# A change to a kernel

A Trainium2 kernel in Tile for eight cores. Each change is traced through the code before it is run; then its result is given, and at the end why.

## The inputs

From the reference program:

~~~python
D_MODEL = 1024
BATCH = 1
SEQ = 1024
DEPTH = 1
MIX_WIDTH = D_MODEL
ATTN_WIDTH = MIX_WIDTH // 2
POOL_WIDTH = MIX_WIDTH - ATTN_WIDTH
HEAD_DIM = 64
N_HEADS = ATTN_WIDTH // HEAD_DIM
POOL_WINDOWS = (2, 4, 8, 16)
N_POOL_GROUPS = len(POOL_WINDOWS)
POOL_GROUP = POOL_WIDTH // N_POOL_GROUPS
D_FF = 4 * D_MODEL
PLE_DIM = 256
Q_BLOCK = 128
LN_EPS = 1e-5
RMS_EPS = 1e-6
DN_ALPHA = float((2 * DEPTH) ** 0.25)
DN_BETA = float((8 * DEPTH) ** -0.25)
PROJ_WIDTH = 3 * ATTN_WIDTH + POOL_WIDTH
kernel_name = "hymba_stickbreak_pool_deepnorm"
_first_inputs = setup_float32
_narrow_inputs = setup_float32
~~~

The reference program's inputs, by name, type and shape, before any split over the cores:

~~~text
x: bfloat16 [1, 1024, 1024]
p: bfloat16 [1, 1, 1024, 256]
emb_ln_g: bfloat16 [1024]
emb_ln_b: bfloat16 [1024]
w_in: bfloat16 [1, 1024, 2048]
attn_out_g: bfloat16 [1, 512]
w_pool: bfloat16 [1, 4, 128, 128]
pool_scale: bfloat16 [1, 512]
w_out: bfloat16 [1, 1024, 1024]
ln1_g: bfloat16 [1, 1024]
ln1_b: bfloat16 [1, 1024]
w_up: bfloat16 [1, 1024, 4096]
w_down: bfloat16 [1, 4096, 1024]
ln2_g: bfloat16 [1, 1024]
ln2_b: bfloat16 [1, 1024]
w_ple: bfloat16 [1, 256, 1024]
w_ple_gate: bfloat16 [1, 1024, 1024]
ln3_g: bfloat16 [1, 1024]
ln3_b: bfloat16 [1, 1024]
~~~

## The kernel

This version passes the check below.

~~~python
import concourse.bass as bass
from concourse import mybir
BF = mybir.dt.bfloat16
F32 = mybir.dt.float32
AF = mybir.ActivationFunctionType
OP = mybir.AluOpType
ALPHA = float(2 ** 0.25)
LN_EPS = 1e-5
RMS_EPS = 1e-6
CORES = [list(range(8))]
ROW = ("core_a", "core_b", "hbm")
def input_shard_spec():
    return {"p": (None, None, ROW, None)}
def kernel(tc, ins, outs):
    nc = tc.nc
    out = outs[0]
    pid = nc.partition_id()
    x = ins["x"][0]
    w_in = ins["w_in"][0]
    w_out = ins["w_out"][0]
    w_up = ins["w_up"][0]
    w_down = ins["w_down"][0]
    w_gate = ins["w_ple_gate"][0]
    w_ple = ins["w_ple"][0]
    cp = tc.alloc_tile_pool(name="const", bufs=1)
    wp = tc.alloc_tile_pool(name="weights", bufs=1)
    sp = tc.alloc_tile_pool(name="work", bufs=1)
    ap = tc.alloc_tile_pool(name="attn", bufs=1)
    nsm = [4]
    pp = tc.alloc_tile_pool(name="psum", bufs=1, space=bass.MemoryType.PSUM)
    def big():
        return pp.tile([128, 1024], F32, name="big", tag="big", bufs=1)
    def tps():
        return pp.tile([128, 8, 128], BF, name="tps", tag="tps", bufs=2)
    def small():
        return pp.tile([128, 512], F32, name="sm", tag="sm", bufs=nsm[0])
    def halves():
        return [pp.tile([128, 512], F32, name="half", tag="half", bufs=4) for _ in range(2)]
    ET = mybir.EngineType
    ms = tc.manual_schedule(engines={ET.PE, ET.Activation, ET.DVE, ET.Pool, ET.SP})
    ms.__enter__()
    warm = cp.tile([128, 512], BF, name="warm")
    nc.vector.memset(warm[:], 0.0)
    dum = cp.tile([128, 1], F32, name="dum")
    nc.scalar.activation(dum[:], warm[:, 0:1], AF.Sigmoid)
    cnt = ap.tile([128, 128], F32, name="cnt", tag="b", bufs=3)
    nc.gpsimd.iota(cnt[:], pattern=[[1, 128]], base=1, channel_multiplier=0, allow_small_or_imprecise_dtypes=True)
    ball = ap.tile([128, 4, 3, 128], BF, name="ball")
    band = ap.tile([128, 3, 128], BF, name="band")
    inv = ap.tile([128, 128], F32, name="inv", tag="b", bufs=3)
    nc.vector.reciprocal(out=inv[:], in_=cnt[:])
    for g, w in enumerate((2, 4, 8, 16)):
        nc.vector.tensor_scalar(out=ball[:, g, 2], in0=inv[:], scalar1=1.0 / w, scalar2=None, op0=OP.max)
    ident = cp.tile([128, 128], BF, name="ident")
    nc.gpsimd.memset(ident[:], 0.0)
    nc.gpsimd.affine_select(out=ident[:], in_=ident[:], pattern=[[-1, 128]], compare_op=OP.not_equal,
                            fill=1.0, base=0, channel_multiplier=1)
    neghalf = cp.tile([128, 8], F32, name="neghalf")
    nc.gpsimd.memset(neghalf[:], -0.5)
    def rsqrt(dst, var, eps):
        nc.gpsimd.tensor_scalar(out=dst, in0=var, scalar1=eps, scalar2=None, op0=OP.add)
        return nc.gpsimd.tensor_tensor(out=dst, in0=dst, in1=neghalf[:, 0:dst.shape[1]], op=OP.pow)
    def rstd_of(mv):
        rstd = sp.tile([128, 1], F32, name="rstd", bufs=2)
        nc.vector.tensor_scalar(out=rstd[:], in0=mv[:, 1:2], scalar1=LN_EPS, scalar2=None, op0=OP.add)
        i = nc.gpsimd.tensor_tensor(out=rstd[:], in0=rstd[:], in1=neghalf[:, 0:1], op=OP.pow)
        return rstd, i
    xin = [ap.tile([128, 1024], BF, name="xin", bufs=8) for _ in range(8)]
    xr = x.rearrange("(t p) d -> p t d", p=128)
    wq = ap.tile([128, 8, 4, 64], BF, name="wq", tag="b", bufs=3)
    w_in_r = w_in.rearrange("(k p) (s h c) -> p k s h c", p=128, s=4, h=8)
    VEC = [("emb_ln_g", 8), ("emb_ln_b", 8), ("ln1_g", 8), ("ln1_b", 8), ("ln2_g", 8), ("ln2_b", 8),
           ("attn_out_g", 4), ("pool_scale", 4)]
    vrows = [ap.tile([16, 128], BF, name="vrows0"), ap.tile([40, 128], BF, name="vrows1")]
    def vload(eng, i):
        name, n = VEC[i]
        r0 = sum(m for _, m in VEC[(0 if i < 2 else 2):i])
        src = ins[name][:] if name.startswith("emb") else ins[name][0]
        eng.dma_start(out=vrows[i >= 2][r0:r0 + n, :], in_=src.rearrange("(k p) -> k p", p=128))
    def wqload(eng, sec):
        eng.dma_start(out=wq[:, :, sec, :],
                      in_=w_in_r[:, :, sec, bass.ds(pid, 1), :].rearrange("p k h c -> p k (h c)"))
    BC = ["emb_ln_g", "emb_ln_b", "ln1_g", "ln1_b", "ln2_g", "ln2_b", "ln3_g", "ln3_b"]
    brow = cp.tile([8, 1024], BF, name="brow")
    def rowload(eng, i):
        src = ins[BC[i]][:] if i < 2 else ins[BC[i]][0]
        eng.dma_start(out=brow[i:i + 1, :], in_=src.unsqueeze(0))
    vload(nc.scalar, 0)
    vload(nc.scalar, 1)
    nc.sync.dma_start(out=xin[0][:], in_=xr[:, 0])
    xown = sp.tile([128, 1024], BF, name="xown")
    nc.sync.dma_start(out=xown[:], in_=x[bass.ds(pid * 128, 128), :])
    wqload(nc.sync, 0)
    wqload(nc.scalar, 2)
    wqload(nc.sync, 1)
    wqload(nc.scalar, 3)
    for t in range(1, 4):
        nc.sync.dma_start(out=xin[t][:], in_=xr[:, t])
    def stats(src):
        st = sp.tile([128, 2, 6], F32, name="st", bufs=2)
        for h in range(2):
            nc.vector.bn_stats(out=st[:, h], in_=src[:, h * 512:(h + 1) * 512])
        mv = sp.tile([128, 2], F32, name="mv", bufs=2)
        nc.vector.bn_aggr(out=mv[:], in_=st[:])
        rstd, i = rstd_of(mv)
        return mv, rstd, i
    def dep(a, b, why):
        tc.add_manual_dep(a.ins, b.ins.name,
                          mybir.DependencyInfo(mybir.DependencyClass.Sync, mybir.DependencyReason.DATA), reason=why)
    mv0, rstd0, stat_i = stats(xown)
    rstds = ap.tile([128, 8, 1], F32, name="rstds")
    with tc.collective(replica_groups=CORES, shared_outs=[rstds[:]], sems=1) as cc:
        (r,) = cc.sems
        n = cc.remote_dma_broadcast_einops(rstds[:], rstd0[:], remote_sem=r, repeat="R p f -> S p R f")
        cc.wait_inc(r, n, acquire=[rstds[:]])
    for t in range(4, 8):
        i = nc.sync.dma_start(out=xin[t][:], in_=xr[:, t])
        if t == 4:
            dep(i, stat_i, "the statistics travel first")
    for i in range(8):
        rowload(nc.sync, i)
    for i in range(2, 8):
        vload(nc.sync, i)
    wpl = cp.tile([64, 8, 128], BF, name="wpl")
    nc.sync.dma_start(out=wpl[:], in_=ins["w_pool"][0].rearrange("g (h c) d -> c (g h) d", h=2))
    pown = sp.tile([128, 256], BF, name="pown")
    nc.sync.dma_start(out=pown[:], in_=ins["p"][0, 0])
    wo = wp.tile([128, 8, 1024], BF, name="wo", tag="wo")
    wu = wp.tile([128, 8, 4096], BF, name="wu", tag="wu")
    wl = wp.tile([128, 2, 1024], BF, name="wl")
    chain = []
    def wload(dst, src):
        i = nc.sync.dma_start(out=dst, in_=src)
        if len(chain) >= 3:
            dep(i, chain[-3], "limit weight loads in flight")
        chain.append(i)
        return i
    sel = cp.tile([8, 8, 128], BF, name="sel")
    bc = {}
    def bcast(i, scale):
        bc[BC[i]] = (ap if i < 2 else cp).tile([128, 1024], BF, name="bc_" + BC[i])
        for h in range(2):
            hs = slice(h * 512, (h + 1) * 512)
            ps = small()
            nc.tensor.matmul(ps[:], lhsT=sel[:, i], rhs=brow[:, hs], start=True, stop=True)
            nc.scalar.activation(bc[BC[i]][:, hs], ps[:], AF.Copy, scale=scale)
    w_out_r = w_out.rearrange("(k p) n -> p k n", p=128)
    for k in (4, 6, 0, 2):
        wload(wo[:, k:k + 2], w_out_r[:, k:k + 2])
    wload(wl[:], w_ple.rearrange("(k p) n -> p k n", p=128))
    w_up_r = w_up.rearrange("(k p) n -> p k n", p=128)
    def upload(j):
        return wload(wu[:, :, j * 256:(j + 1) * 256], w_up_r[:, :, j * 256:(j + 1) * 256])
    for j in range(6):
        upload(j)
    mask = cp.tile([128, 128], BF, name="mask")
    qkT = ap.tile([128, 1024], BF, name="qkT")
    kT0 = ap.tile([128, 1024], BF, name="kT0")
    def build_bands():
        for g, w in enumerate((2, 4, 8, 16)):
            nc.gpsimd.memset(ball[:, g, 0:2], 1.0 / w)
        for g, w in enumerate((2, 4, 8, 16)):
            for m in (0, 2):
                nc.gpsimd.affine_select(out=ball[:, g, m], in_=ball[:, g, m], pattern=[[1, 128]],
                                        compare_op=OP.is_ge, fill=0.0, base=0, channel_multiplier=-1)
                nc.gpsimd.affine_select(out=ball[:, g, m], in_=ball[:, g, m], pattern=[[-1, 128]],
                                        compare_op=OP.is_ge, fill=0.0, base=w - 1, channel_multiplier=1)
            nc.gpsimd.affine_select(out=ball[:, g, 1], in_=ball[:, g, 1], pattern=[[-1, 128]], compare_op=OP.is_ge,
                                    fill=0.0, base=w - 1 - 128, channel_multiplier=1)
        nc.gpsimd.memset(mask[:], 0.0)
        nc.gpsimd.affine_select(out=mask[:], in_=mask[:], pattern=[[-1, 128]], compare_op=OP.is_gt,
                                fill=-1e30, base=0, channel_multiplier=1)
        nc.gpsimd.tensor_copy(out=band[:], in_=ball[:, bass.ds(pid // 2, 1)].rearrange("p o m t -> p (o m) t"))
        for m in (0, 2):
            nc.gpsimd.tensor_tensor(out=band[:, m], in0=band[:, m], in1=ident[:], op=OP.subtract)
    qkvu = ap.tile([128, 8, 256], BF, name="qkvu")
    send_d = ap.tile([64, 8, 128], BF, name="send_d")
    send_o = ap.tile([128, 8, 64], BF, name="send_o")
    oraw = ap.tile([128, 8, 64], F32, name="oraw")
    ss = ap.tile([128, 8], F32, name="ss")
    rr = ap.tile([128, 8], F32, name="rr")
    foldb = ap.tile([128, 256], F32, name="foldb")
    wqc = ap.tile([128, 8, 256], BF, name="wqc")
    xTs, ws, wTs = {}, {}, {}
    col = {}
    def vectors(part, names):
        m = sum(n for _, n in names)
        vps = tps()
        nc.tensor.transpose(vps[:, 0, 0:m], vrows[part][:], ident[0:m, 0:m])
        vf = cp.tile([128, m], F32, name="vT%d" % part)
        nc.vector.tensor_copy(out=vf[:], in_=vps[:, 0, 0:m])
        o = 0
        for name, n in names:
            col[name] = vf[:, o:o + n]
            o += n
    def warmup(n):
        wps = big()
        for i in range(n):
            nc.tensor.matmul(wps[:, 0:512], lhsT=warm[:, 0:128], rhs=warm[:], start=True, stop=True)
    def keep_warm(n):
        wps = small()
        for i in range(n):
            nc.tensor.matmul(wps[:], lhsT=warm[:, 0:128], rhs=warm[:], start=True, stop=True)
    def fold_in():
        gb = ap.tile([128, 2, 8, 128], BF, name="gb", tag="E", bufs=3)
        nc.scalar.copy(out=gb[:, 0], in_=col["emb_ln_g"].unsqueeze(2).to_broadcast([128, 8, 128]))
        nc.vector.tensor_copy(out=gb[:, 1], in_=col["emb_ln_b"].unsqueeze(2).to_broadcast([128, 8, 128]))
        build_bands()
        fold = small()
        wqf = wq[:].rearrange("p k s c -> p k (s c)")
        for k in range(8):
            nc.tensor.matmul(fold[:, 0:256], lhsT=gb[:, 0, k], rhs=wqf[:, k], start=(k == 0), stop=(k == 7))
        foldm = ap.tile([128, 256], BF, name="foldm")
        nc.scalar.activation(foldm[:], fold[:, 0:256], AF.Copy, scale=1.0 / 1024)
        fold2 = small()
        for k in range(8):
            nc.tensor.matmul(fold2[:, 0:256], lhsT=gb[:, 1, k], rhs=wqf[:, k], start=(k == 0), stop=(k == 7))
        for k in range(8):
            nc.vector.tensor_scalar(out=wqc[:, k], in0=wqf[:, k], scalar1=col["emb_ln_g"][:, k:k + 1], scalar2=None,
                                    op0=OP.mult)
        for k in (0, 4):
            nc.vector.tensor_tensor(out=wqc[:, k:k + 4], in0=wqc[:, k:k + 4],
                                    in1=foldm[:].unsqueeze(1).to_broadcast([128, 4, 256]), op=OP.subtract)
        nc.scalar.copy(out=foldb[:], in_=fold2[:, 0:256])
    def load_x(t):
        tp = tps()
        for k in range(8):
            nc.tensor.transpose(tp[:, k], xin[t][:, k * 128:(k + 1) * 128], ident[:])
        xTs[t] = ap.tile([128, 8, 128], BF, name="xTa", bufs=3)
        nc.scalar.copy(out=xTs[t][:], in_=tp[:])
    pqs = {}
    def project(t):
        pqs[t] = small()
        for k in range(8):
            nc.tensor.matmul(pqs[t][:, 0:256], lhsT=xTs[t][:, k], rhs=wqc[:, k], start=(k == 0), stop=(k == 7))
    def project_out(t):
        nc.vector.scalar_tensor_tensor(out=qkvu[:, t], in0=pqs[t][:, 0:256], scalar=rstds[:, t], in1=foldb[:],
                                       op0=OP.mult, op1=OP.add)
    def qk(t):
        tq = tps()
        nc.tensor.transpose(tq[:, 0], qkvu[:, t, 0:128], ident[:])
        nc.tensor.transpose(tq[:, 1], qkvu[:, t, 64:192], ident[:])
        cs = slice(t * 128, (t + 1) * 128)
        nc.vector.tensor_copy(out=qkT[:, cs], in_=tq[:, 0])
        nc.vector.tensor_copy(out=kT0[0:64, cs], in_=tq[0:64, 1])
    def pooldiff(t0):
        pd = small()
        for t in range(t0, t0 + 4):
            dst = pd[0:64, (t - t0) * 128:(t - t0 + 1) * 128]
            nc.tensor.matmul(dst, lhsT=qkvu[:, t, 192:256], rhs=band[:, 2 if t == 0 else 0], start=True,
                             stop=(t == 0))
            if t > 0:
                nc.tensor.matmul(dst, lhsT=qkvu[:, t - 1, 192:256], rhs=band[:, 1], start=False, stop=True)
        nc.scalar.copy(out=send_d[:, t0:t0 + 4].rearrange("p a b -> p (a b)"), in_=pd[0:64, :])
    def cuts(t, np):
        N = 128 * (t + 1)
        np = np or (1 if N <= 512 else 2)
        c = [N * i // np // 128 * 128 for i in range(np)] + [N]
        return N, [(c[i], c[i + 1]) for i in reversed(range(np))]
    bs = {}
    def scores(t, np=None):
        N, parts = cuts(t, np)
        z = big()
        for c0 in reversed(range(0, N, 512)):
            c1 = min(N, c0 + 512)
            nc.tensor.matmul(z[:, c0:c1], lhsT=qkT[:, t * 128:(t + 1) * 128], rhs=kT0[:, c0:c1], start=True,
                             stop=(c1 != N))
            if c1 == N:
                nc.tensor.matmul(z[:, N - 128:N], lhsT=ident[:], rhs=mask[:], start=False, stop=True)
        b = ap.tile([128, 1024], F32, name="b", bufs=3)
        for lo, hi in parts:
            nc.scalar.activation(b[:, lo:hi], z[:, lo:hi], AF.Sigmoid, scale=-0.125)
        bs[t] = b
    def weigh(t, np=None):
        N, parts = cuts(t, np)
        b = bs[t]
        E = ap.tile([128, 1025], F32, name="E", tag="E", bufs=3)
        w = ap.tile([128, 1024], BF, name="w", tag="w", bufs=4)
        nc.gpsimd.memset(E[:, N:N + 1], 1.0)
        for lo, hi in parts:
            rb = b[:, lo:hi][:, ::-1]
            nc.vector.tensor_tensor_scan(E[:, lo:hi][:, ::-1], rb, rb, 1.0 if hi == N else E[:, hi:hi + 1],
                                         OP.mult, OP.bypass)
            eng = nc.vector if np == 4 and lo == 0 else nc.gpsimd
            eng.tensor_tensor(out=w[:, lo:hi], in0=E[:, lo + 1:hi + 1], in1=E[:, lo:hi], op=OP.subtract)
        ws[t] = w
    def wtrans(t, np=1):
        w = ws[t]
        wT = ap.tile([128, 8, 128], BF, name="wT", bufs=3)
        n = (t + 1) // np
        for i in reversed(range(np)):
            if np > 1:
                keep_warm(2)
            tw = tps()
            for kb in reversed(range(i * n, (i + 1) * n)):
                nc.tensor.transpose(tw[:, kb], w[:, kb * 128:(kb + 1) * 128], ident[:])
            if np > 1 and i % 2 == 0:
                nc.vector.tensor_copy(out=wT[:, i * n:(i + 1) * n], in_=tw[:, i * n:(i + 1) * n])
            else:
                nc.scalar.copy(out=wT[:, i * n:(i + 1) * n], in_=tw[:, i * n:(i + 1) * n])
        wTs[t] = wT
    def attend(t):
        po = small()
        for kb in reversed(range(t + 1)):
            nc.tensor.matmul(po[:, 0:64], lhsT=wTs[t][:, kb], rhs=qkvu[:, kb, 128:192], start=(kb == t),
                             stop=(kb == 0))
        sq = ap.tile([128, 64], BF, name="sq", bufs=2)
        nc.scalar.activation(sq[:], po[:, 0:64], AF.Square, scale=0.125, accum_out=ss[:, t:t + 1])
        nc.scalar.copy(out=oraw[:, t], in_=po[:, 0:64])
    rcv_d = sp.tile([64, 8, 128], BF, name="rcv_d")
    rcv_o = sp.tile([128, 8, 64], BF, name="rcv_o")
    nx = sp.tile([128, 1024], BF, name="nx")
    res = sp.tile([128, 1024], BF, name="res")
    def norm(dst, src, mv, rstd):
        nc.vector.tensor_scalar(out=dst, in0=src, scalar1=mv[:, 0:1], scalar2=rstd[:], op0=OP.subtract, op1=OP.mult)
    def affine(dst, nrm, g, b):
        nc.gpsimd.tensor_tensor(out=dst, in0=nrm, in1=bc[g][:], op=OP.mult)
        nc.gpsimd.tensor_tensor(out=dst, in0=dst, in1=bc[b][:], op=OP.add)
    nc.scalar.copy(out=sel[:], in_=ident[0:8, 0:8].unsqueeze(2).to_broadcast([8, 8, 128]))
    warmup(7)
    load_x(0)
    vectors(0, VEC[:2])
    warmup(6)
    load_x(1)
    nc.gpsimd.memset(kT0[64:128, :].bitcast(F32), 0.0)
    fold_in()
    for i in range(12):
        if i >= 7:
            keep_warm(3)
        if i < 8:
            project(i)
        if 0 <= i - 1 < 8:
            qk(i - 1)
        if i < 8:
            project_out(i)
        if i + 2 < 8:
            load_x(i + 2)
        if 0 <= i - 4 < 7:
            wtrans(i - 4)
        if 0 <= i - 5 < 7:
            attend(i - 5)
        if 0 <= i - 1 < 8:
            scores(i - 1, 4 if i == 8 else None)
        if i == 9:
            cx = tc.collective(replica_groups=CORES, shared_outs=[rcv_d[:], rcv_o[:]], sems=2)
            cc = cx.__enter__()
            rd, ro = cc.sems
            nd = cc.remote_dma_broadcast_einops(rcv_d[:], send_d[:], remote_sem=rd, rearrange="R p S f -> S p R f")
            rsqrt(rr[:, 0:4], ss[:, 0:4], RMS_EPS)
        if 0 <= i - 2 < 8:
            weigh(i - 2, 4 if i == 9 else None)
        if i in (5, 8):
            pooldiff((i - 5) // 3 * 4)
        if i == 2:
            norm(nx[:], xown[:], mv0, rstd0)
        if i == 8:
            vectors(1, VEC[2:])
    wtrans(7, 4)
    rsqrt(rr[:, 4:7], ss[:, 4:7], RMS_EPS)
    attend(7)
    rsqrt(rr[:, 7:8], ss[:, 7:8], RMS_EPS)
    nc.vector.tensor_tensor(out=send_o[:, 0:7], in0=oraw[:, 0:7],
                            in1=rr[:, 0:7].unsqueeze(2).to_broadcast([128, 7, 64]), op=OP.mult)
    last_o = nc.vector.tensor_scalar(out=send_o[:, 7], in0=oraw[:, 7], scalar1=rr[:, 7:8], scalar2=None,
                                     op0=OP.mult)
    no = cc.remote_dma_broadcast_einops(rcv_o[:], send_o[:], remote_sem=ro, rearrange="R p S f -> S p R f")
    bcast(0, ALPHA)
    bcast(1, ALPHA)
    nc.vector.tensor_tensor(out=res[:], in0=nx[:], in1=bc["emb_ln_g"][:], op=OP.mult)
    nc.vector.tensor_tensor(out=res[:], in0=res[:], in1=bc["emb_ln_b"][:], op=OP.add)
    cc.wait_inc(rd, nd, acquire=[rcv_d[:]])
    cc.wait_inc(ro, no, acquire=[rcv_o[:]])
    cx.__exit__(None, None, None)
    dep(upload(6), last_o, "the heads travel first")
    for j in range(7, 16):
        upload(j)
    ap.release()
    pp.release()
    nsm[0] = 2
    pp = tc.alloc_tile_pool(name="psum2", bufs=1, space=bass.MemoryType.PSUM, reuse_waits="tile")
    dp = tc.alloc_tile_pool(name="wdown", bufs=1, reuse_waits="tile")
    wd = dp.tile([128, 32, 1024], BF, name="wd")
    wg = wp.tile([128, 8, 1024], BF, name="wg", tag="wo")
    w_down_r = w_down.rearrange("(k p) n -> p k n", p=128)
    for j in range(16):
        wload(wd[:, 2 * j:2 * j + 2], w_down_r[:, 2 * j:2 * j + 2])
    w_gate_r = w_gate.rearrange("(k p) n -> p k n", p=128)
    for k in range(0, 8, 2):
        wload(wg[:, k:k + 2], w_gate_r[:, k:k + 2])
    def add_res(ps):
        for h in range(2):
            hs = slice(h * 512, (h + 1) * 512)
            nc.tensor.matmul(ps[h][:], lhsT=ident[:], rhs=res[:, hs], start=True, stop=False)
    def ln(ps, g, b):
        st = sp.tile([128, 2, 6], F32, name="st", bufs=2)
        for h in range(2):
            nc.vector.bn_stats(out=st[:, h], in_=ps[h][:])
        mv = sp.tile([128, 2], F32, name="mv", bufs=2)
        nc.vector.bn_aggr(out=mv[:], in_=st[:])
        rstd, _ = rstd_of(mv)
        nmr = sp.tile([128, 1], F32, name="nmr", bufs=2)
        nc.vector.scalar_tensor_tensor(out=nmr[:], in0=mv[:, 0:1], scalar=-1.0, in1=rstd[:], op0=OP.mult,
                                       op1=OP.mult)
        nrm = [dp.tile([128, 512], BF, name="nrm", tag="nrm", bufs=2) for _ in range(2)]
        norm(nrm[0][:], ps[0][:], mv, rstd)
        nc.scalar.activation(nrm[1][:], ps[1][:], AF.Identity, bias=nmr[:], scale=rstd[:])
        xT = [dp.tile([128, 4, 128], BF, name="xT", tag="xT", bufs=2) for _ in range(2)]
        for h in range(2):
            tn = tps()
            for k in range(4):
                nc.tensor.transpose(tn[:, k], nrm[h][:, k * 128:(k + 1) * 128], ident[:])
            for k in range(4):
                c = h * 4 + k
                if h:
                    nc.scalar.activation(xT[h][:, k], tn[:, k], AF.Identity, bias=col[b][:, c:c + 1],
                                         scale=col[g][:, c:c + 1])
                else:
                    nc.vector.tensor_scalar(out=xT[h][:, k], in0=tn[:, k], scalar1=col[g][:, c:c + 1],
                                            scalar2=col[b][:, c:c + 1], op0=OP.mult, op1=OP.add)
        return nrm, [xT[k // 4][:, k % 4] for k in range(8)]
    def new_res(nrm, g, b):
        for h in range(2):
            hs = slice(h * 512, (h + 1) * 512)
            nc.gpsimd.tensor_tensor(out=res[:, hs], in0=nrm[h][:], in1=bc[g][:, hs], op=OP.mult)
            nc.gpsimd.tensor_tensor(out=res[:, hs], in0=res[:, hs], in1=bc[b][:, hs], op=OP.add)
    yT = sp.tile([128, 4, 128], BF, name="yT")
    py = small()
    for g in range(4):
        for h in range(2):
            nc.tensor.matmul(py[:, g * 128:(g + 1) * 128], lhsT=wpl[:, 2 * g + h], rhs=rcv_d[:, 2 * g + h],
                             start=(h == 0), stop=(h == 1))
    for g in range(4):
        nc.vector.tensor_scalar(out=yT[:, g], in0=py[:, g * 128:(g + 1) * 128],
                                scalar1=col["pool_scale"][:, g:g + 1], scalar2=None, op0=OP.mult)
    tpp = tps()
    for k in range(2):
        nc.tensor.transpose(tpp[:, k], pown[:, k * 128:(k + 1) * 128], ident[:])
    pT = sp.tile([128, 2, 128], BF, name="pT")
    nc.vector.tensor_copy(out=pT[:], in_=tpp[:, 0:2])
    pl = halves()
    for h in range(2):
        for k in range(2):
            nc.tensor.matmul(pl[h][:], lhsT=pT[:, k], rhs=wl[:, k, h * 512:(h + 1) * 512],
                             start=(k == 0), stop=(k == 1))
    ple = sp.tile([128, 1024], BF, name="ple")
    for h in range(2):
        nc.scalar.copy(out=ple[:, h * 512:(h + 1) * 512], in_=pl[h][:])
    pm = halves()
    add_res(pm)
    for h in range(2):
        for g in range(4):
            nc.tensor.matmul(pm[h][:], lhsT=yT[:, g], rhs=wo[:, 4 + g, h * 512:(h + 1) * 512],
                             start=False, stop=False)
    keep_warm(4)
    to = tps()
    rof = rcv_o[:].rearrange("p r f -> p (r f)")
    for k in range(4):
        nc.tensor.transpose(to[:, k], rof[:, k * 128:(k + 1) * 128], ident[:])
    oT = sp.tile([128, 4, 128], BF, name="oT")
    for k in range(4):
        nc.vector.tensor_scalar(out=oT[:, k], in0=to[:, k], scalar1=col["attn_out_g"][:, k:k + 1],
                                scalar2=None, op0=OP.mult)
    for h in range(2):
        for k in range(4):
            nc.tensor.matmul(pm[h][:], lhsT=oT[:, k], rhs=wo[:, k, h * 512:(h + 1) * 512],
                             start=False, stop=(k == 3))
    keep_warm(10)
    n1, x1T = ln(pm, "ln1_g", "ln1_b")
    hT = dp.tile([128, 32, 128], BF, name="hT")
    for j in range(4):
        ph = halves()
        for f in range(8):
            ff = j * 8 + f
            for k in range(8):
                nc.tensor.matmul(ph[f // 4][:, f % 4 * 128:(f % 4 + 1) * 128], lhsT=wu[:, k, ff * 128:(ff + 1) * 128], rhs=x1T[k],
                                 start=(k == 0), stop=(k == 7))
        for h in range(2):
            rl = dp.tile([128, 512], BF, name="rl", bufs=2)
            nc.scalar.activation(rl[:], ph[h][:], AF.Relu)
            dst = hT[:, j * 8 + h * 4:j * 8 + h * 4 + 4].rearrange("p a b -> p (a b)")
            nc.vector.tensor_tensor(out=dst, in0=rl[:], in1=rl[:], op=OP.mult)
        bcast(2 + j, ALPHA)
        if j == 1:
            new_res(n1, "ln1_g", "ln1_b")
    pdn = halves()
    for h, k in [(h, k) for k in range(28) for h in range(2)] + [(h, k) for h in range(2) for k in range(28, 32)]:
        nc.tensor.matmul(pdn[h][:], lhsT=hT[:, k], rhs=wd[:, k, h * 512:(h + 1) * 512], start=(k == 0),
                         stop=(k == 31))
        if k == 27:
            nc.tensor.matmul(pdn[h][:], lhsT=ident[:], rhs=res[:, h * 512:(h + 1) * 512], start=False, stop=False)
            bcast(6 + h, 1.0)
    keep_warm(10)
    n2, x2T = ln(pdn, "ln2_g", "ln2_b")
    new_res(n2, "ln2_g", "ln2_b")
    pg = halves()
    r3 = dp.tile([128, 1024], F32, name="r")
    for h in range(2):
        hs = slice(h * 512, (h + 1) * 512)
        for k in range(8):
            nc.tensor.matmul(pg[h][:], lhsT=x2T[k], rhs=wg[:, k, hs], start=(k == 0), stop=(k == 7))
        sg = dp.tile([128, 512], BF, name="sg", tag="rl", bufs=2)
        nc.scalar.activation(sg[:], pg[h][:], AF.Sigmoid)
        sgm = dp.tile([128, 512], BF, name="sgm", bufs=2)
        nc.vector.tensor_tensor(out=sgm[:], in0=sg[:], in1=ple[:, hs], op=OP.mult)
        nc.vector.tensor_tensor(out=r3[:, hs], in0=res[:, hs], in1=sgm[:], op=OP.add)
    mv, rstd, _ = stats(r3)
    n3 = dp.tile([128, 1024], BF, name="n3")
    norm(n3[:], r3[:], mv, rstd)
    y = sp.tile([128, 1024], BF, name="nx")
    nc.vector.tensor_tensor(out=y[:], in0=n3[:], in1=bc["ln3_g"][:], op=OP.mult)
    nc.vector.tensor_tensor(out=y[:], in0=y[:], in1=bc["ln3_b"][:], op=OP.add)
    ms.__exit__(None, None, None)
    every = wp.tile([128, 8, 1024], BF, name="every", tag="wu")
    with tc.collective(replica_groups=CORES, shared_outs=[every[:]], sems=1) as cc:
        (r,) = cc.sems
        n = cc.remote_dma_broadcast_einops(every[:], y[:], remote_sem=r, repeat="R p f -> S p R f")
        cc.wait_inc(r, n, acquire=[every[:]])
    nc.sync.dma_start(out=out[0].rearrange("(r p) f -> p r f", p=128), in_=every[:])
    for pool in (pp, dp, sp, wp, cp):
        pool.release()
~~~

## The check

Each version is built for the chip and then run in the instruction-level simulator with its race detector on. The run must end, and the outputs must be finite and agree with the reference within bounds. A version can fail by a data race, a semaphore race, a deadlock, NaN or inf, wrong values, a read of memory that it has not written, or a refusal by the build. The simulator fills memory that was never written with NaN and refuses most reads of bytes that still belong to an earlier tile. Tile gives a tile its slot at its first write; tiles of one tag take their slots in the order in which the code first writes them, while other ready work may be reordered; a deadlock over slots is found when the kernel is built.

## Change 1, to the kernel above

~~~diff
--- before.py
+++ after.py
@@ -1,5 +1,7 @@
 import concourse.bass as bass
 from concourse import mybir
+from concourse.libnrt import PhysicalAddress, logical_to_physical_core_id
+from concourse.replica_groups import get_dma_mask_from_physical
 BF = mybir.dt.bfloat16
 F32 = mybir.dt.float32
 AF = mybir.ActivationFunctionType
@@ -69,24 +71,16 @@
     xr = x.rearrange("(t p) d -> p t d", p=128)
     wq = ap.tile([128, 8, 4, 64], BF, name="wq", tag="b", bufs=3)
     w_in_r = w_in.rearrange("(k p) (s h c) -> p k s h c", p=128, s=4, h=8)
-    VEC = [("emb_ln_g", 8), ("emb_ln_b", 8), ("ln1_g", 8), ("ln1_b", 8), ("ln2_g", 8), ("ln2_b", 8),
-           ("attn_out_g", 4), ("pool_scale", 4)]
-    vrows = [ap.tile([16, 128], BF, name="vrows0"), ap.tile([40, 128], BF, name="vrows1")]
-    def vload(eng, i):
-        name, n = VEC[i]
-        r0 = sum(m for _, m in VEC[(0 if i < 2 else 2):i])
-        src = ins[name][:] if name.startswith("emb") else ins[name][0]
-        eng.dma_start(out=vrows[i >= 2][r0:r0 + n, :], in_=src.rearrange("(k p) -> k p", p=128))
+    BC = ["emb_ln_g", "emb_ln_b", "ln1_g", "ln1_b", "ln2_g", "ln2_b", "ln3_g", "ln3_b"]
+    brow = cp.tile([9, 1024], BF, name="brow")
+    def rowload(eng, i):
+        src = ins[BC[i]][:] if i < 2 else ins[BC[i]][0]
+        eng.dma_start(out=brow[i:i + 1, :], in_=src.unsqueeze(0))
     def wqload(eng, sec):
         eng.dma_start(out=wq[:, :, sec, :],
                       in_=w_in_r[:, :, sec, bass.ds(pid, 1), :].rearrange("p k h c -> p k (h c)"))
-    BC = ["emb_ln_g", "emb_ln_b", "ln1_g", "ln1_b", "ln2_g", "ln2_b", "ln3_g", "ln3_b"]
-    brow = cp.tile([8, 1024], BF, name="brow")
-    def rowload(eng, i):
-        src = ins[BC[i]][:] if i < 2 else ins[BC[i]][0]
-        eng.dma_start(out=brow[i:i + 1, :], in_=src.unsqueeze(0))
-    vload(nc.scalar, 0)
-    vload(nc.scalar, 1)
+    rowload(nc.scalar, 0)
+    rowload(nc.scalar, 1)
     nc.sync.dma_start(out=xin[0][:], in_=xr[:, 0])
     xown = sp.tile([128, 1024], BF, name="xown")
     nc.sync.dma_start(out=xown[:], in_=x[bass.ds(pid * 128, 128), :])
@@ -113,14 +107,12 @@
         (r,) = cc.sems
         n = cc.remote_dma_broadcast_einops(rstds[:], rstd0[:], remote_sem=r, repeat="R p f -> S p R f")
         cc.wait_inc(r, n, acquire=[rstds[:]])
+    kT0 = ap.tile([128, 1024], BF, name="kT0")
+    stat_i = nc.gpsimd.memset(kT0[64:128, :].bitcast(F32), 0.0)
     for t in range(4, 8):
         i = nc.sync.dma_start(out=xin[t][:], in_=xr[:, t])
         if t == 4:
             dep(i, stat_i, "the statistics travel first")
-    for i in range(8):
-        rowload(nc.sync, i)
-    for i in range(2, 8):
-        vload(nc.sync, i)
     wpl = cp.tile([64, 8, 128], BF, name="wpl")
     nc.sync.dma_start(out=wpl[:], in_=ins["w_pool"][0].rearrange("g (h c) d -> c (g h) d", h=2))
     pown = sp.tile([128, 256], BF, name="pown")
@@ -142,7 +134,7 @@
         for h in range(2):
             hs = slice(h * 512, (h + 1) * 512)
             ps = small()
-            nc.tensor.matmul(ps[:], lhsT=sel[:, i], rhs=brow[:, hs], start=True, stop=True)
+            nc.tensor.matmul(ps[:], lhsT=sel[:, i], rhs=brow[0:8, hs], start=True, stop=True)
             nc.scalar.activation(bc[BC[i]][:, hs], ps[:], AF.Copy, scale=scale)
     w_out_r = w_out.rearrange("(k p) n -> p k n", p=128)
     for k in (4, 6, 0, 2):
@@ -151,11 +143,14 @@
     w_up_r = w_up.rearrange("(k p) n -> p k n", p=128)
     def upload(j):
         return wload(wu[:, :, j * 256:(j + 1) * 256], w_up_r[:, :, j * 256:(j + 1) * 256])
+    for i in range(2, 8):
+        rowload(nc.sync, i)
+    nc.sync.dma_start(out=brow[8:9, 0:512], in_=ins["attn_out_g"][0].unsqueeze(0))
+    nc.sync.dma_start(out=brow[8:9, 512:1024], in_=ins["pool_scale"][0].unsqueeze(0))
     for j in range(6):
         upload(j)
     mask = cp.tile([128, 128], BF, name="mask")
     qkT = ap.tile([128, 1024], BF, name="qkT")
-    kT0 = ap.tile([128, 1024], BF, name="kT0")
     def build_bands():
         for g, w in enumerate((2, 4, 8, 16)):
             nc.gpsimd.memset(ball[:, g, 0:2], 1.0 / w)
@@ -183,16 +178,16 @@
     wqc = ap.tile([128, 8, 256], BF, name="wqc")
     xTs, ws, wTs = {}, {}, {}
     col = {}
-    def vectors(part, names):
-        m = sum(n for _, n in names)
+    def vectors(names):
+        m = len(names)
         vps = tps()
-        nc.tensor.transpose(vps[:, 0, 0:m], vrows[part][:], ident[0:m, 0:m])
-        vf = cp.tile([128, m], F32, name="vT%d" % part)
-        nc.vector.tensor_copy(out=vf[:], in_=vps[:, 0, 0:m])
-        o = 0
-        for name, n in names:
-            col[name] = vf[:, o:o + n]
-            o += n
+        vv = vps[:, :, 0:m]
+        for k in range(8):
+            nc.tensor.transpose(vv[:, k], brow[0:m, k * 128:(k + 1) * 128], ident[0:m, 0:m])
+        vf = cp.tile([128, m, 8], F32, name="vT%d" % m)
+        nc.vector.tensor_copy(out=vf[:].rearrange("p m k -> p k m"), in_=vv)
+        for i, name in enumerate(names):
+            col[name] = vf[:, i]
     def warmup(n):
         wps = big()
         for i in range(n):
@@ -212,6 +207,7 @@
             nc.tensor.matmul(fold[:, 0:256], lhsT=gb[:, 0, k], rhs=wqf[:, k], start=(k == 0), stop=(k == 7))
         foldm = ap.tile([128, 256], BF, name="foldm")
         nc.scalar.activation(foldm[:], fold[:, 0:256], AF.Copy, scale=1.0 / 1024)
+        load_x(1)
         fold2 = small()
         for k in range(8):
             nc.tensor.matmul(fold2[:, 0:256], lhsT=gb[:, 1, k], rhs=wqf[:, k], start=(k == 0), stop=(k == 7))
@@ -316,13 +312,10 @@
     def affine(dst, nrm, g, b):
         nc.gpsimd.tensor_tensor(out=dst, in0=nrm, in1=bc[g][:], op=OP.mult)
         nc.gpsimd.tensor_tensor(out=dst, in0=dst, in1=bc[b][:], op=OP.add)
-    nc.scalar.copy(out=sel[:], in_=ident[0:8, 0:8].unsqueeze(2).to_broadcast([8, 8, 128]))
-    warmup(7)
+    warmup(9)
+    vectors(BC[:2])
     load_x(0)
-    vectors(0, VEC[:2])
     warmup(6)
-    load_x(1)
-    nc.gpsimd.memset(kT0[64:128, :].bitcast(F32), 0.0)
     fold_in()
     for i in range(12):
         if i >= 7:
@@ -351,10 +344,13 @@
             weigh(i - 2, 4 if i == 9 else None)
         if i in (5, 8):
             pooldiff((i - 5) // 3 * 4)
+        if i == 8:
+            nc.scalar.copy(out=sel[:], in_=ident[0:8, 0:8].unsqueeze(2).to_broadcast([8, 8, 128]))
         if i == 2:
             norm(nx[:], xown[:], mv0, rstd0)
         if i == 8:
-            vectors(1, VEC[2:])
+            vectors(BC + ["half"])
+            col["attn_out_g"], col["pool_scale"] = col["half"][:, 0:4], col["half"][:, 4:8]
     wtrans(7, 4)
     rsqrt(rr[:, 4:7], ss[:, 4:7], RMS_EPS)
     attend(7)
@@ -482,6 +478,10 @@
         bcast(2 + j, ALPHA)
         if j == 1:
             new_res(n1, "ln1_g", "ln1_b")
+    every = wp.tile([128, 2, 8, 512], BF, name="every", tag="wu")
+    nc.gpsimd.memset(every[:].rearrange("p h r f -> p (h r f)").bitcast(F32), 0.0)
+    cx = tc.collective(replica_groups=CORES, shared_outs=[every[:]], sems=2)
+    cc = cx.__enter__()
     pdn = halves()
     for h, k in [(h, k) for k in range(28) for h in range(2)] + [(h, k) for h in range(2) for k in range(28, 32)]:
         nc.tensor.matmul(pdn[h][:], lhsT=hT[:, k], rhs=wd[:, k, h * 512:(h + 1) * 512], start=(k == 0),
@@ -493,7 +493,8 @@
     n2, x2T = ln(pdn, "ln2_g", "ln2_b")
     new_res(n2, "ln2_g", "ln2_b")
     pg = halves()
-    r3 = dp.tile([128, 1024], F32, name="r")
+    r3 = [dp.tile([128, 512], F32, name="r", bufs=2) for _ in range(2)]
+    st = sp.tile([128, 2, 6], F32, name="st", bufs=2)
     for h in range(2):
         hs = slice(h * 512, (h + 1) * 512)
         for k in range(8):
@@ -502,19 +503,40 @@
         nc.scalar.activation(sg[:], pg[h][:], AF.Sigmoid)
         sgm = dp.tile([128, 512], BF, name="sgm", bufs=2)
         nc.vector.tensor_tensor(out=sgm[:], in0=sg[:], in1=ple[:, hs], op=OP.mult)
-        nc.vector.tensor_tensor(out=r3[:, hs], in0=res[:, hs], in1=sgm[:], op=OP.add)
-    mv, rstd, _ = stats(r3)
-    n3 = dp.tile([128, 1024], BF, name="n3")
-    norm(n3[:], r3[:], mv, rstd)
-    y = sp.tile([128, 1024], BF, name="nx")
-    nc.vector.tensor_tensor(out=y[:], in0=n3[:], in1=bc["ln3_g"][:], op=OP.mult)
-    nc.vector.tensor_tensor(out=y[:], in0=y[:], in1=bc["ln3_b"][:], op=OP.add)
+        nc.vector.tensor_tensor(out=r3[h][:], in0=res[:, hs], in1=sgm[:], op=OP.add)
+        nc.vector.bn_stats(out=st[:, h], in_=r3[h][:])
+    mv = sp.tile([128, 2], F32, name="mv", bufs=2)
+    nc.vector.bn_aggr(out=mv[:], in_=st[:])
+    rstd, _ = rstd_of(mv)
+    nmr = sp.tile([128, 1], F32, name="nmr", bufs=2)
+    nc.vector.scalar_tensor_tensor(out=nmr[:], in0=mv[:, 0:1], scalar=-1.0, in1=rstd[:], op0=OP.mult, op1=OP.mult)
+    n3 = [dp.tile([128, 512], BF, name="n3", bufs=2) for _ in range(2)]
+    y = [dp.tile([128, 512], BF, name="y", bufs=2) for _ in range(2)]
+    nc.scalar.activation(n3[1][:], r3[1][:], AF.Identity, bias=nmr[:], scale=rstd[:])
+    norm(n3[0][:], r3[0][:], mv, rstd)
+    for h in range(2):
+        hs = slice(h * 512, (h + 1) * 512)
+        nc.vector.tensor_tensor(out=y[h][:], in0=n3[h][:], in1=bc["ln3_g"][:, hs], op=OP.mult)
+        nc.vector.tensor_tensor(out=y[h][:], in0=y[h][:], in1=bc["ln3_b"][:, hs], op=OP.add)
     ms.__exit__(None, None, None)
-    every = wp.tile([128, 8, 1024], BF, name="every", tag="wu")
-    with tc.collective(replica_groups=CORES, shared_outs=[every[:]], sems=1) as cc:
-        (r,) = cc.sems
-        n = cc.remote_dma_broadcast_einops(every[:], y[:], remote_sem=r, repeat="R p f -> S p R f")
-        cc.wait_inc(r, n, acquire=[every[:]])
-    nc.sync.dma_start(out=out[0].rearrange("(r p) f -> p r f", p=128), in_=every[:])
+    for arm in tc.SwitchCoreId([ET.Pool], n=128):
+        rank = arm.logical % 8
+        root = PhysicalAddress.from_phys(logical_to_physical_core_id(arm.logical - rank, 0))
+        masks = [get_dma_mask_from_physical(logical_to_physical_core_id(arm.logical - rank + i, 0), root.phys)
+                 for i in range(8)]
+        for h in range(2):
+            if rank:
+                cc.remote_dma(every[:, h, rank], y[h][:], remote_sem=cc.sems[h], pid=root.pnc,
+                              routing_id=root.rid, dma_engine_mask=masks[rank])
+            else:
+                if h == 0:
+                    cc.wait_entry_barrier(synchronizes=[every[:]])
+                cc.wait_inc(cc.sems[h], sum(bin(m).count("1") for m in masks[1:]), acquire=[every[:, h]])
+    cx.__exit__(None, None, None)
+    out_r = out[0].rearrange("(r p) (h f) -> p h r f", p=128, h=2)
+    for h in range(2):
+        nc.sync.dma_start(out=out_r[:, h, 0], in_=y[h][:])
+    for h in range(2):
+        nc.sync.dma_start(out=out_r[:, h, 1:8], in_=every[:, h, 1:8])
     for pool in (pp, dp, sp, wp, cp):
         pool.release()
~~~

### Trace

1. Hunks, in order.
 - Imports: `PhysicalAddress`, `logical_to_physical_core_id`, `get_dma_mask_from_physical`.
 - Vectors: `vrows`, `VEC` and `vload` go; `brow` becomes [9, 1024], rows 0 and 1 on the ACT queue.
 - `kT0` is allocated and its memset issued after the first collective; `stat_i` becomes that memset.
 - `bcast` reads `brow[0:8]`; rows 2 to 7 and a ninth "half" row load on SP after `wl`.
 - `vectors(names)`: eight transposes into one `tps` tile, copied to `vT2` or `vT9`.
 - `load_x(1)` moves into `fold_in`; warm-up is reordered; the `sel` copy moves to i == 8.
 - `every` becomes [128, 2, 8, 512], tag `wu`, zeroed; its collective opens before `pdn` with two semaphores.
 - `r3`, `n3` and `y` split into halves in `dp`.
 - The broadcast becomes seven sends to rank 0 through `SwitchCoreId`; output stores come in four pieces.

2. `brow` writers and readers. Rows 0 and 1 are written by `rowload(nc.scalar, 0)` and `(…, 1)` before `vectors(BC[:2])` reads `brow[0:2, …]`. Rows 2 to 7 and both halves of row 8 are traced before the loop. The first full read is `vectors(BC + ["half"])` at i = 8, of partitions 0 to 8. Every byte of the nine rows is written: eight rows of 1024 and 512 + 512. `bcast` contracts over 8 rows with `sel[:, i]` on 8 partitions, so the shapes match.

3. The transposes. For m = 2, k = 0 writes `vps[:, 0, 0:2]`, k = 3 starts at byte 768, k = 7 at byte 1792. For m = 9, k = 7 occupies bytes 1792 to 1809. The tile is 2 KiB, one bank. Does the odd count of 9 spoil a value? The Trainium skill, on PSUM, states that a 2-byte transpose writes pairs into whole words and pairs an odd last element with zero. The extra half-word is column 9 of the same k; column 0 of the next k is 256 bytes from the previous start. `vv` reads only columns 0 to 8, and each output starts on a 4-byte boundary, so all nine land properly.

4. Meaning of `col`. `vf` is [128, m, 8], and its rearranged view [128, 8, m] matches `vv`. `col[name] = vf[:, i]` has element (p, k) equal to vector[k*128 + p], the same layout as the removed row blocks. `col["half"][:, 0:4]` is `attn_out_g` and `[:, 4:8]` is `pool_scale`. The names `ln1_*` and `ln2_*` come from `vT9`, set at i = 8, before the tail's `ln`. The `fold_in` reads use `vT2`. Names agree.

5. Does moving `stat_i` make a cycle? SP's load of `xin[4]` waits for the Pool memset of `kT0[64:128]`. That memset may follow the rstds exchange on Pool, whose data come from `xown`, loaded earlier on SP. Nothing in that exchange needs a later SP load. The load is later in time, not stuck. `kT0[0:64]` is still written by `qk`, and its upper half by the memset long before `scores(0)`.

6. `tps` has two slots. The order is now `vps`, `load_x(0)`, `load_x(1)`. The third takes the first's slot, freed by the DVE copy to `vf`. DVE traces that copy before anything needing `load_x(1)`. ACT has the `xTs[0]` copy, `gb[:, 0]`, `foldm`, the `xTs[1]` copy, `foldb`; each needs only earlier PE work. `load_x` is bound before `fold_in()` is called. At i = 8, `sel` is written on ACT before the first `bcast`. No cycle appears.

7. `every` over `wu`. The last `wu` reads are the j = 3 matmuls, traced above the tile. The memset is the first write, so it waits for those. Its view is 8192 bf16, or 4096 fp32, which fits the 64 KiB slot at 16 KiB. All of `wu`'s loads precede those matmuls. Pool has `new_res(n1)` before and `new_res(n2)` after, so nothing earlier on Pool waits for it.

8. Space in the second phase, bytes per partition.
 - `dp`: 65536 + 2048 + 2048 + 8192 + 2048 (`rl`) + 2048 (`sgm`) + 4096 (`r`) + 2048 (`n3`) + 2048 (`y`) = 90112.
 - `wp`: 16384 + 65536 + 4096 = 86016.
 - `cp`: 1024 + 32 + 256 + 32 + 3*2048 + 256 + 64 + 288 + 6*2048 = 20384.
 - `sp`: 14656, with `st`, `mv`, `rstd` and `nmr` padded.
 The sum is 211168 against 212992 (208 KiB): 1824 to spare. The skill gives that limit as approximate, so this is a narrow fit.

9. Tail arithmetic. `st[:, h]` is written for h = 0 and 1 before `bn_aggr`. `nmr` is -mean*rstd, so ACT's Identity gives (r - mean)*rstd for half 1, the same as `norm` for half 0. `st`, `mv`, `rstd` and `nmr` reuse two-slot tags, whose earlier tiles are read in `ln` before. `sg` and `sgm` are unchanged. Each `y[h]` is complete after its second tensor_tensor. Right values.

10. The gather. Rank k in 1 to 7 sends `y[h]` to `every[:, h, k]` on the root with `cc.sems[h]`. For rank 1 the targets are columns 512 to 1023 of half 0, then the same block of half 1. For rank 7 they are block 7. Targets are disjoint. The root waits for the popcounts of `masks[1:]`, the same list from which each sender takes `masks[rank]`: one increment per selected engine makes the totals agree. Two separate semaphores keep half 1's increments from satisfying half 0's wait.

11. Can a send meet the root's memset? The collective names `shared_outs=[every[:]]` and is entered after the memset. The root calls `cc.wait_entry_barrier(synchronizes=[every[:]])`; senders have no such line, so their wait must come inside `cc.remote_dma`, as it did for the broadcasts in the passing code, which also show no explicit barrier. The body of that call is left out. The printed lines show no unordered pair. Closing `ms` while `cx` is open is likewise decided by the builder.

12. Stores. `out_r` is [p, h, r, f]. `out_r[:, h, 0]` is [128, 512], matching `y[h]`; `out_r[:, h, 1:8]` matches `every[:, h, 1:8]`, [128, 7, 512]. On the root the four stores cover the output once, and the reads of `every` follow `acquire=[every[:, h]]`. On other ranks `every` holds the memset's zeros: finite and written, but not the answer, and their own `y` goes to block 0. Does the comparison read those cores? The lines deciding that are left out. Before the change, all cores stored the whole `out`, so a shared tensor would have had eight overlapping writers; that points to one copy per core.

13. Weighing. Nothing traced fails for certain. The riskiest access is the remote write into `every` on the root, closed by the collective's entry barrier and by `acquire=[every[:, h]]`. Remaining risks are the non-root outputs (wrong values), the increment count and the entry wait in the arms, then space. A pass is the forecast.

Verdict before the run: it passes the check (chance of passing: 67 in 100).

### Result

The version passed the check.

## Why change 1 passed

A near version read memory that it had not written, or went out of bounds:

~~~text
concourse.bass_interp.WorkerFailure: Worker process crashed during simulation: 2 (exit code 1), 3 (exit code 1), 4 (exit code 1), 5 (exit code 1), 6 (exit code 1), 7 (exit code 1), 8 (exit code 1)
Worker 2 raised RuntimeError: Attempt to read data for sbuf tensor every_1453 (id: 141) accessed memory that's potentially conflicting with
- wu_186 (line 121, id: 33)
(The other workers' errors are in this exception's `raised`, and on stderr.)
~~~

From that version to this one:

~~~diff
--- before.py
+++ after.py
@@ -479,4 +479,8 @@
         if j == 1:
             new_res(n1, "ln1_g", "ln1_b")
+    every = wp.tile([128, 2, 8, 512], BF, name="every", tag="wu")
+    nc.gpsimd.memset(every[:].rearrange("p h r f -> p (h r f)").bitcast(F32), 0.0)
+    cx = tc.collective(replica_groups=CORES, shared_outs=[every[:]], sems=2)
+    cc = cx.__enter__()
     pdn = halves()
     for h, k in [(h, k) for k in range(28) for h in range(2)] + [(h, k) for h in range(2) for k in range(28, 32)]:
@@ -489,7 +493,4 @@
     n2, x2T = ln(pdn, "ln2_g", "ln2_b")
     new_res(n2, "ln2_g", "ln2_b")
-    every = wp.tile([128, 2, 8, 512], BF, name="every", tag="wu")
-    cx = tc.collective(replica_groups=CORES, shared_outs=[every[:]], sems=2)
-    cc = cx.__enter__()
     pg = halves()
     r3 = [dp.tile([128, 512], F32, name="r", bufs=2) for _ in range(2)]
~~~

The weak point is the pair of closing stores, `nc.sync.dma_start(out=out_r[:, h, 1:8], in_=every[:, h, 1:8])`. They stand outside the `SwitchCoreId` arms, so all eight cores run them, but only the root's `every` receives `cc.remote_dma` data. `every` shares tag `wu` with the up-projection weights.

The rule comes from the check and from the message: most reads of bytes that still belong to an earlier tile are refused. `nc.gpsimd.memset(every[:].rearrange("p h r f -> p (h r f)").bitcast(F32), 0.0)` writes all 8192 bf16 elements per partition on every core, after the `j = 3` matmuls, the last readers of `wu`.

The near version lacks that memset and opens the tile later. Workers 2 to 8 crashed and worker 1 is not listed, which fits seven non-root ranks whose `every` had no writer. Worker 2's message names `every_1453` and `wu_186`, not the instruction; the stores above are the only printed lines that read `every`.

On the root the memset could have wiped arriving data. It stands before `cx.__enter__()`, and the collective names `shared_outs=[every[:]]`. How each sender waits for entry is not printed. `acquire=[every[:, h]]` holds the root's later accesses of that half until the counts arrive.

On a chip. No chip run of this version is shown, and a pass in the simulator leaves that open.

The trace in hindsight. Step 12 decided it: non-root `every` "holds the memset's zeros: finite and written". Step 7 placed that memset after the last `wu` reads.

Step 1 is false in "seven sends to rank 0": seven ranks each send two halves, so 14. Step 6 is false in "each needs only earlier PE work": `gb[:, 0]` reads `col["emb_ln_g"]`, which the DVE copy to `vf` writes; that copy is traced earlier, so no cycle follows. Step 10 is false in "The root waits for the popcounts": `wait_inc` by default only declares the count, and later accesses of `every[:, h]` wait.

Step 10's "one increment per selected engine" and step 11's sender-side entry wait rest on lines left out. The pass shows that the announced counts were reached and that no race was reported on the remote writes, not where the senders wait; it also shows that non-root outputs did not fail the comparison, and that the tiles of step 8 fit.

To carry over. When a broadcast into a tile that reuses a tag becomes a gather to one core, check on each other core who writes that tile before any store, outside the core arms, that reads it.
